# A change to a kernel

A Trainium2 kernel in Tile. Each change is traced through the code before it is run; then its result is given, and at the end why.

## The inputs

From the reference program:

~~~python
D_MODEL = 1024
BATCH = 1
SEQ = 256
DEPTH = 2
CHUNK = 64
N_EVEN = (DEPTH + 1) // 2
N_ODD = DEPTH // 2
EPS = 1e-6
NEG_INF = -1e30
FOX_HEADS = 8
FOX_HEAD_DIM = 64
FOX_WIDTH = FOX_HEADS * FOX_HEAD_DIM
Q_BLOCK = 2 * CHUNK
POOL_WINDOWS = (2, 4, 8, 16)
POOL_GROUPS = 4
POOL_GROUP_DIM = 128
POOL_WIDTH = POOL_GROUPS * POOL_GROUP_DIM
EVEN_IN_WIDTH = 3 * FOX_WIDTH + FOX_HEADS + POOL_WIDTH
EVEN_MIX_WIDTH = FOX_WIDTH + POOL_WIDTH
SSM_WIDTH = D_MODEL
SSM_GROUP = 16
SSM_GROUPS = SSM_WIDTH // SSM_GROUP
SSM_STATE = 64
DT_MIN = 1e-3
DT_MAX = 1e-1
D_FF = 2816
N_EXPERTS = 8
TOP_K = 2
kernel_name = "hybrid_fox_pool_s5_moe_trunk"
~~~

The reference program's inputs, by name, type and shape:

~~~text
x: float32 [1, 256, 1024]
even_mix_norm: float32 [1, 1024]
even_w_in: float32 [1, 1024, 2056]
even_b_forget: float32 [1, 8]
even_w_pool: float32 [1, 4, 128, 128]
even_pool_scale: float32 [1, 512]
even_w_out: float32 [1, 1024, 1024]
even_ffn_norm: float32 [1, 1024]
even_ffn_w1: float32 [1, 1024, 2816]
even_ffn_w3: float32 [1, 1024, 2816]
even_ffn_w2: float32 [1, 2816, 1024]
odd_mix_norm: float32 [1, 1024]
odd_w_in: float32 [1, 1024, 1024]
ssm_a_re: float32 [1, 64, 64]
ssm_a_im: float32 [1, 64, 64]
ssm_log_dt: float32 [1, 64]
ssm_b_re: float32 [1, 64, 64, 16]
ssm_b_im: float32 [1, 64, 64, 16]
ssm_c_re: float32 [1, 64, 16, 64]
ssm_c_im: float32 [1, 64, 16, 64]
ssm_d: float32 [1, 1024]
odd_w_glu_a: float32 [1, 1024, 1024]
odd_w_glu_b: float32 [1, 1024, 1024]
odd_moe_norm: float32 [1, 1024]
router_w: float32 [1, 1024, 8]
router_b: float32 [1, 8]
expert_w1: float32 [1, 8, 1024, 2816]
expert_w3: float32 [1, 8, 1024, 2816]
expert_w2: float32 [1, 8, 2816, 1024]
final_norm: float32 [1024]
~~~

## The kernel

This version passes the check below. Parts that the changes do not touch are left out, as marked.

~~~python
from contextlib import ExitStack
import concourse.bass as bass
from concourse import mybir
F32 = mybir.dt.float32
F32R = mybir.dt.float32r
BF16 = mybir.dt.bfloat16
I32 = mybir.dt.int32
U32 = mybir.dt.uint32
AF = mybir.ActivationFunctionType
OP = mybir.AluOpType
AX = mybir.AxisListType
PSUM = bass.MemoryType.PSUM
D = 1024
T = 256
KC = 8
DFF = 2816
NBLK = DFF // 256
NE = 8
EPS = 1e-6
NEG = -1e30
PI = 3.141592653589793
RND = 12582912.0
NPAR = 301
NR2 = 8
NF = 5
T_IN, T_OUT, T_FFN, T_ODD, T_GLU = 0, 8, 12, 45, 49
KW = (4, 2, 2, 3)
def trunk_kernel(tc, x, par, cb, w_pool, wt, we, final_norm, out):
    nc = tc.nc
    ve, sc, gp, pe = nc.vector, nc.scalar, nc.gpsimd, nc.tensor
    def ap(t, off, dims):
        return bass.AP(tensor=t.tensor, offset=t.offset + off, ap=dims)
    def f32(a):
        return a.bitcast(F32)
    def tpool(name, bufs=1, **kw):
        return tc.tile_pool(name=name, bufs=bufs, reuse_waits="tile", **kw)
    es = ExitStack()
    def pool(name, bufs=1, **kw):
        return es.enter_context(tpool(name, bufs, **kw))
    with es:
# ... lines 41 to 46 left out
        def ytile():
            return ps_y.tile([128, 512], F32, name="y", tag="y")
        def ptile():
            return ps_p.tile([128, 512], F32, name="p", tag="p")
        def ttile():
            return ps_t.tile([128, 512], F32, name="t", tag="t")
        def after(*ins):
            e = ExitStack()
            for i in ins:
                e.enter_context(tc.issue_after(i.ins))
            return e
        ring = {"pools": [rawp] * 3, "i": 0}
        def raw_tile():
            p = ring["pools"][ring["i"] % len(ring["pools"])]
            ring["i"] += 1
            return p.tile([128, 2048], F32, name="raw", tag="hl" if p is hip else "raw")
        def load(w, i):
            r = raw_tile()
            nc.sync.dma_start(out=r, in_=ap(w, i * 128 * 2048, [[2048, 128], [1, 2048]]))
            return r
        ring2 = {"pools": [hip] * 6, "i": 0}
        class Halves:
            def __init__(self):
                self.a = []
            def __getitem__(self, i):
                c = i[1]
                k = c.start // 1024
                return self.a[k][:, c.start - k * 1024:c.stop - k * 1024]
        def split(r, n=1):
            h, lo = Halves(), Halves()
            w = 1024 // n
            for k in range(2):
                p = ring2["pools"][ring2["i"] % len(ring2["pools"])]
                ring2["i"] += 1
                hl = p.tile([128, 2, 1024], F32R, name="hl", tag="hl")
# ... lines 82 to 89 left out
        def mm3(o, lh, ll, rh, rl, start, stop):
            pe.matmul(o, lh, rh, start=start, stop=False)
            pe.matmul(o, lh, rl, start=False, stop=False)
            pe.matmul(o, ll, rh, start=False, stop=stop)
        xt = const.tile([128, 2, D], F32, name="xt")
        for tb in range(2):
            nc.sync.dma_start(out=xt[:, tb], in_=ap(x, tb * 128 * D, [[D, 128], [1, D]]))
        pk = const.tile([128, NPAR], F32, name="pk")
# ... lines 98 to 102 left out
        ii = const.tile([128, 128], I32, name="ii")
        gp.iota(ii, pattern=[[1, 128]], base=0, channel_multiplier=-1)
        ident = const.tile([128, 128], F32, name="ident")
        iid = ve.tensor_scalar(ident, ii, 0.0, None, op0=OP.is_equal)
        mhalf = const.tile([128, 2], F32, name="mhalf")
        ve.memset(mhalf, -0.5)
        warm = const.tile([128, 2], F32, name="warm")
        def preload(func):
            return sc.activation(warm, mhalf, func)
        preload(AF.Exp)
        def keep_clock(n, *behind):
            with after(*behind):
                t = ttile()
                for _ in range(n):
                    pe.matmul(t[:, 0:128], ident, ident, start=True, stop=True)
        keep_clock(20)
        small = pool("small", bufs=1)
        def rms(src, junk):
            ssq = small.tile([128, 2], F32, name="ssq", tag="ssq")
            for tb in range(2):
                i0 = sc.activation(junk, src[:, tb], AF.Square, accum_out=ssq[:, tb:tb + 1])
            v = small.tile([128, 2], F32, name="v", tag="v")
            i1 = ve.tensor_scalar(v, ssq, 1.0 / D, EPS, op0=OP.mult, op1=OP.add)
            r = small.tile([128, 2], F32, name="r", tag="r")
            return r, (i0, i1, gp.tensor_tensor(r, v, mhalf, op=OP.pow))
        def rms1(src, junk):
            ssq = small.tile([128, 1], F32, name="ssq1", tag="ssq1")
            sc.activation(junk, src, AF.Square, accum_out=ssq)
            v = small.tile([128, 1], F32, name="v1", tag="v1")
            ve.tensor_scalar(v, ssq, 1.0 / D, EPS, op0=OP.mult, op1=OP.add)
            r = small.tile([128, 1], F32, name="r1", tag="r1")
            rms1.last = gp.tensor_tensor(r, v, mhalf[:, 0:1], op=OP.pow)
            return r
        def make_hT(src, gi, hh, hl, perm=False, tb_first=True, bank=ttile, parts=(0, 1)):
            for a in parts:
                for b in range(2):
# ... lines 139 to 159 left out
        mag = const.tile([128, 32], F32, name="mag")
        u = const.tile([128, 2, 32], F32, name="u")
        def s5_angles(q):
            dt = q.tile([128, 32], F32, name="dt")
            sc.activation(dt, prm[:, 2], AF.Exp)
            zr = q.tile([128, 32], F32, name="zr")
            ve.tensor_mul(zr, prm[:, 0], dt)
            sc.activation(mag, zr, AF.Exp)
            th_ = q.tile([128, 32], F32, name="th_")
            ve.tensor_mul(th_, prm[:, 1], dt)
            kk = q.tile([128, 32], F32, name="kk")
# ... lines 171 to 176 left out
            hpi = q.tile([128, 1], F32, name="hpi")
# ... lines 178 to 180 left out
        with ExitStack() as e0:
            a0 = e0.enter_context(tpool("a0", 1))
            ones = a0.tile([128, 256], F32, name="ones")
            ve.memset(ones, 1.0)
            sel_i = a0.tile([128, 4, 8], I32, name="sel_i")
            gp.iota(sel_i, pattern=[[-32, 4], [-1, 8]], base=0, channel_multiplier=1)
            sel = a0.tile([128, 4, 8], F32, name="sel")
            ve.tensor_scalar(sel, sel_i, 0.0, None, op0=OP.is_equal)
            asel = a0.tile([128, 4], F32, name="asel")
            ve.tensor_reduce(asel, sel, axis=AX.X, op=OP.add)
            a3 = a0.tile([128, 1], F32, name="a3")
            ve.tensor_add(a3, asel[:, 1:2], asel[:, 3:4])
            cneg = a0.tile([128, 4], F32, name="cneg")
            ve.tensor_scalar(cneg, asel, -1.0, None, op0=OP.mult)
            msel = a0.tile([128, 8], F32, name="msel")
            ve.tensor_add(msel, sel[:, 1], sel[:, 3])
            nsel = a0.tile([128, 8], F32, name="nsel")
            ve.tensor_add(nsel, sel[:, 0], sel[:, 2])
            mask = a0.tile([128, 4, 128], BF16, name="mask")
# ... lines 200 to 202 left out
            identb = a0.tile([128, 128], BF16, name="identb")
            ve.tensor_copy(identb, ident)
            cnt_i = a0.tile([128, 16], I32, name="cnt_i")
            gp.iota(cnt_i, pattern=[[1, 16]], base=1, channel_multiplier=0)
            invc = a0.tile([128, 4, 256], F32, name="invc")
# ... lines 208 to 211 left out
            wfh = a0.tile([128, 8, 4, 32], F32R, name="wfh")
            wfl = a0.tile([128, 8, 4, 32], F32R, name="wfl")
            gp.memset(f32(wfh[:]), 0.0)
            gp.memset(f32(wfl[:]), 0.0)
            xn = a0.tile([128, 2, D], F32, name="xn", tag="b8")
# ... lines 217 to 220 left out
            h0h = a0.tile([128, KC, T], F32R, name="h0h")
            h0l = a0.tile([128, KC, T], F32R, name="h0l")
# ... lines 223 to 244 left out
            z = a0.tile([128, 256], F32, name="z")
            ve.tensor_scalar(z, fgp[:, 0:256], bfg, None, op0=OP.add)
            az = a0.tile([128, 256], F32, name="az")
# ... lines 248 to 251 left out
            fc = a0.tile([128, 256], F32, name="fc")
            ve.tensor_tensor_scan(fc, ones, z, 0.0, op0=OP.mult, op1=OP.add)
            fh = a0.tile([128, 256], F32R, name="fh")
            sc.copy(fh, fc)
            fl = a0.tile([128, 256], F32, name="fl")
            ve.tensor_sub(fl, fc, f32(fh[:]))
            ft = a0.tile([128, 256], F32, name="ft")
            ve.tensor_scalar(ft, fl, asel[:, 2:3], a3, op0=OP.mult, op1=OP.add)
            fA = a0.tile([128, 256], F32R, name="fA")
            ve.scalar_tensor_tensor(fA, f32(fh[:]), asel[:, 0:1], ft, op0=OP.mult, op1=OP.add)
            fg = a0.tile([128, 256], F32, name="fg")
            ve.tensor_scalar(fg, fl, cneg[:, 3:4], None, op0=OP.mult)
            ve.scalar_tensor_tensor(fg, f32(fh[:]), cneg[:, 1:2], fg, op0=OP.mult, op1=OP.add)
            fB = a0.tile([128, 8, 256], F32R, name="fB")
# ... lines 266 to 269 left out
            wpl = a0.tile([128, 4, 128], F32, name="wpl")
            nc.sync.dma_start(out=wpl, in_=ap(w_pool, 0, [[128, 128], [128 * 128, 4], [1, 128]]))
            pABC = a0.tile([128, 3, 4, 272], F32, name="pABC", tag="b12")
# ... lines 273 to 280 left out
            pl = a0.tile([128, 4, 256], F32, name="pl")
# ... lines 282 to 284 left out
            mh = a0.tile([128, KC, T], F32R, name="mh")
            ml = a0.tile([128, KC, T], F32R, name="ml")
            qz = a0.tile([128, 8, 256], F32, name="qz")
            with after(rms1.last):
                gp.memset(qz, 0.0)
            kT = a0.tile([128, 4, 256], F32, name="kT")
            vs = a0.tile([128, 2, 512], F32, name="vs")
# ... lines 292 to 327 left out
            mx = a0.tile([128, 2, 8], F32, name="mx")
            sm = a0.tile([128, 2, 8], F32, name="sm")
            pT = a0.tile([128, 8, 3, 128], F32, name="pT", tag="b12")
            pS = [a0.tile([128, 8, 128], F32, name="pS0"), a0.tile([128, 8, 256], F32, name="pS1", tag="b8")]
# ... lines 332 to 397 left out
        def ffn_in(A, hh, hl, ntb, rs, ru):
            gs = []
            for tb in range(ntb):
# ... lines 401 to 408 left out
                g1 = gu[0].tile([128, 256], F32, name="g1", tag="g1")
# ... lines 410 to 413 left out
        def ffn_T(gs):
            ntb = len(gs)
            w = 128 * ntb
            t = ttile()
            v = t[:, 0:2 * w].rearrange("p (f t) -> p f t", f=2)
            for f in range(2):
                for tb in range(ntb):
                    i0 = pe.transpose(v[:, f, tb * 128:(tb + 1) * 128], gs[tb][:, f * 128:(f + 1) * 128], ident)
            th = gu[0].tile([128, 2, w], F32R, name="th", tag=f"th{ntb}", bufs=2)
            tl = gu[0].tile([128, 2, w], F32R, name="tl", tag=f"tl{ntb}", bufs=2)
            ffn_T.last = i0, sc.copy(th, v), ve.tensor_sub(tl, v, f32(th[:]))
            return th, tl
        def ffn_out(ys, th, tl, B, first, last, fs=(0, 1), tbs=None):
            h, lo = B
            n = len(ys)
# ... lines 429 to 441 left out
        def cmul(e, o_r, o_i, a_r, a_i, b_r, b_i, t1, t2):
            e.tensor_mul(t1, a_i, b_i)
            e.tensor_mul(t2, a_i, b_r)
            e.tensor_mul(o_r, a_r, b_r)
            e.tensor_mul(o_i, a_r, b_i)
            e.tensor_sub(o_r, o_r, t1)
            e.tensor_add(o_i, o_i, t2)
        def unit(e, v, t1, t2):
            e.tensor_mul(t1, v[:, 0], v[:, 0])
            e.tensor_mul(t2, v[:, 1], v[:, 1])
            e.tensor_add(t1, t1, t2)
            e.tensor_scalar(t1, t1, -0.5, 1.5, op0=OP.mult, op1=OP.add)
            e.tensor_mul(v[:, 0], v[:, 0], t1)
            e.tensor_mul(v[:, 1], v[:, 1], t1)
        def square(e, o, v, t1, t2):
            e.tensor_mul(t1, v[:, 1], v[:, 1])
            e.tensor_mul(o[:, 1], v[:, 0], v[:, 1])
            e.tensor_mul(o[:, 0], v[:, 0], v[:, 0])
            e.tensor_sub(o[:, 0], o[:, 0], t1)
            e.tensor_add(o[:, 1], o[:, 1], o[:, 1])
            unit(e, o, t1, t2)
        s5 = ExitStack()
        s5p = s5.enter_context(tpool("s5p", 1))
        with ExitStack() as e1:
            f1 = e1.enter_context(tpool("f1", 1))
            gu[0] = e1.enter_context(tpool("gu", 2))
            h1h = f1.tile([128, KC, T], F32R, name="h1h")
            h1l = f1.tile([128, KC, T], F32R, name="h1l")
            la = make_hT(xt, 1, h1h, h1l)
            junk = f1.tile([128, D], BF16, name="junk")
            with after(*la):
                r1, (rsq, rv, rpow) = rms(xt, junk)
            W1 = s5p.tile([128, 32, 2, 64], F32, name="W1")
            Wu = s5p.tile([128, 32, 2, 5, 16], F32, name="Wu")
            TT = s5p.tile([128, 32, 4, 16], F32, name="TT")
            m4 = s5p.tile([128, 32], F32, name="m4")
            cm = s5p.tile([128, 2], F32, name="cm")
            rmk = s5p.tile([128, 2], F32, name="rmk")
            gp.memset(TT, 0.0)
            NP = 8
            def bc(a, n=16):
                return a.unsqueeze(2).to_broadcast([128, a.shape[1], n])
            def prep():
                with ExitStack() as e2:
                    q = e2.enter_context(tpool("q", 1))
                    usq = q.tile([128, 6, 2, 32], F32, name="usq")
                    with ExitStack() as e3:
                        qq = e3.enter_context(tpool("qq", 1))
                        CB = qq.tile([128, 4, 32, 16], F32, name="CB")
                        nc.sync.dma_start(out=CB, in_=ap(cb, 0, [[2048, 128], [1, 2048]]))
                        def sml(name, n=1):
                            return qq.tile([128, n, 32] if n > 1 else [128, 32], F32, name=name)
# ... lines 494 to 496 left out
                        e32 = qq.tile([128, 32], F32, name="e32")
                        ve.tensor_reduce(e32, ident.rearrange("p (b c) -> p c b", b=4), axis=AX.X, op=OP.add)
                        ve.tensor_reduce(rmk, e32.rearrange("p (g h) -> p g h", g=2), axis=AX.X, op=OP.add)
                        e16 = qq.tile([128, 16], F32, name="e16")
# ... lines 501 to 504 left out
                        pw = qq.tile([128, 5, 2, 32], F32, name="pw")
# ... lines 506 to 529 left out
                        bb = qq.tile([128, 2, 32, 16], F32, name="bb")
                        bt1 = qq.tile([128, NP, 4, 16], F32, name="bt1")
                        bt2 = qq.tile([128, NP, 4, 16], F32, name="bt2")
                        f1_, f2_ = (t.rearrange("p a b c -> p (a b) c") for t in (bt1, bt2))
                        cmul(gp, bb[:, 0], bb[:, 1], bc(cf[:, 0]), bc(cf[:, 1]), CB[:, 2], CB[:, 3], f1_, f2_)
                        td = qq.tile([128, 32, 16], F32, name="td")
# ... lines 536 to 562 left out
                        def consume(c0, V):
                            cs = slice(c0, c0 + NP)
                            Vd = qq.tile([128, NP, 2, 4, 2, 16], F32, name="Vd")
                            Bm = qq.tile([128, NP, 2, 2, 16], F32, name="Bm")
# ... lines 567 to 591 left out
                        V = [qq.tile([128, 2, NP, 4, 16], F32, name=f"V{i}") for i in range(2)]
# ... lines 593 to 606 left out
                    rc = tab.tile([128, 32, 64], F32, name="rc", tag="t0")
                    rs_ = tab.tile([128, 32, 64], F32, name="rs_", tag="t1")
                    U = tab.tile([128, 32, 2, 32], F32, name="U", tag="t2")
                    tabs.extend((tab, rc, rs_, U))
                    qt = e2.enter_context(tpool("qt", 1))
                    tb1 = qt.tile([128, 32, 32], F32, name="tb1")
                    tb2 = qt.tile([128, 32, 32], F32, name="tb2")
# ... lines 614 to 627 left out
            for b in range(NBLK):
                with after(*((rsq, rv) if b == 1 else ())):
                    A = [split(load(wt, T_FFN + 3 * b + s)) for s in range(2)]
# ... lines 631 to 633 left out
                if prev is not None:
                    B = split(load(wt, T_FFN + 3 * b - 1))
# ... lines 636 to 652 left out
            h2h = f4.tile([128, KC, T], F32R, name="h2h")
            h2l = f4.tile([128, KC, T], F32R, name="h2l")
            def add(tb):
                for nb in range(2):
                    o = xt[:, tb, nb * 512:nb * 512 + 512]
                    ve.tensor_add(o, o, ys[tb][nb])
            B = split(load(wt, T_FFN + 3 * NBLK - 1))
# ... lines 660 to 673 left out
        dec = [f3a.tile([128, 4, 64], F32, name=f"dec{i}", bufs=1) for i in range(2)]
        for d_ in dec:
            gp.memset(d_[:, :, 0:1], 0.0)
        def s5_in(gI):
            P4 = slice(4 * gI, 4 * gI + 4)
            u4v = U[:, P4].rearrange("p a b c -> p a (b c)")
            um = f3a.tile([128, 2, 4, 64], F32, name="um", tag="um")
# ... lines 681 to 693 left out
            t1 = f3a.tile([128, 2, 4, 64], F32, name="t1", tag="t1")
            t2 = f3a.tile([128, 2, 4, 64], F32, name="t2", tag="t2")
            ve.tensor_mul(t1, ev, cb_)
            ve.tensor_mul(t2, ev, sb_)
            ep = f3a.tile([128, 2, 256], F32, name="ep", tag="ep")
# ... lines 699 to 704 left out
            t3 = f3a.tile([128, 2, 4, 64], F32, name="t3", tag="t1")
            t4 = f3a.tile([128, 2, 4, 64], F32, name="t4", tag="t2")
            ve.tensor_mul(t3, zv, cb_)
            ve.tensor_mul(t4, zv, sb_)
            xs = f3a.tile([128, 2, 4, 64], F32, name="xs", tag="xs")
# ... lines 710 to 713 left out
        with e5:
            identp = f4.tile([128, 4, 32], F32, name="identp")
            ve.tensor_copy(identp, ident.rearrange("p (c j) -> p j c", j=4))
            uu = f4.tile([128, 2, D], F32, name="uu")
# ... lines 718 to 720 left out
            r2p = f4.tile([128, 2], F32, name="r2p")
            ins = []
            for nb in range(2):
                W = W0
                if nb:
                    with after(*la):
                        W = [split(load(wt, T_ODD + 2 * nb + s)) for s in range(2)]
# ... lines 728 to 747 left out
        gh = gpool.tile([128, KC, T], F32R, name="gh")
        gl = gpool.tile([128, KC, T], F32R, name="gl")
        with ExitStack() as e4:
            f3 = e4.enter_context(tpool("f3", 1))
            def s5_mm(gI, um, xs):
                P4 = slice(4 * gI, 4 * gI + 4)
                w3 = (f3 if gI % 2 else f3a).tile([128, 8, 4, 2, 16], F32, name="w3", tag="w3", bufs=1)
# ... lines 755 to 765 left out
                gg = f3.tile([64, 4, 4, 32], F32, name="gg", tag="gg", bufs=2)
# ... lines 767 to 769 left out
            def s5_T(gI, gg):
                t = ttile()
                for j in range(4):
                    pe.transpose(t[:, j * 64:(j + 1) * 64], gg[:, j].rearrange("p a n -> p (a n)"), ident[0:64, 0:64])
                tv = t[:, 0:256].rearrange("p (j c) -> p j c", j=4)
                hv = gh[:, gI].rearrange("p (c j) -> p j c", j=4)
                lv = gl[:, gI].rearrange("p (c j) -> p j c", j=4)
                sc.copy(hv, tv)
                ve.tensor_sub(lv, tv, f32(hv))
            def glu(bk, W, kc, tb=(0, 1)):
                h, lo = W
                k = kc % 4
                for b in tb:
                    sl = slice(b * 128, b * 128 + 128)
                    mm3(bk[b], gh[:, kc, sl], gl[:, kc, sl], h[:, k * 512:(k + 1) * 512],
                        lo[:, k * 512:(k + 1) * 512], kc == 0, kc == 7)
            def glu_out(bk, nb, sgp):
                for tb in range(2):
                    sg = sgp.tile([128, 512], F32, name="sg", tag="sg")
                    sc.activation(sg, bk[0][tb], AF.Sigmoid)
                    ve.tensor_mul(sg, bk[1][tb], sg)
                    o = xt[:, tb, nb * 512:nb * 512 + 512]
                    ve.tensor_add(o, o, sg)
            def glu0(kc):
                if kc % 4 == 0:
                    glu0.W = [split(load(wt, T_GLU + 2 * wi + kc // 4)) for wi in range(2)]
                if kc == 0:
                    glu0.bk = [[ytile(), ytile()] for _ in range(2)]
                for wi in range(2):
                    glu(glu0.bk[wi], glu0.W[wi], kc)
# ... lines 800 to 812 left out
        upp = rt.tile([128, 128], BF16, name="upp")
        ve.tensor_scalar(upp, ii, 0.0, None, op0=OP.is_gt)
        onb = rt.tile([128, 128], BF16, name="onb")
        ve.memset(onb, 1.0)
        rw = rt.tile([128, KC, NE], F32, name="rw")
        for kc in range(KC):
            ve.tensor_scalar(rw[:, kc], rw0[:, kc], gcol[:, 24 + kc:25 + kc], None, op0=OP.mult)
        ssq = rt.tile([128, 5], F32, name="ssq")
        v = rt.tile([128, 2], F32, name="v")
        r3 = rt.tile([128, 2], F32, name="r3")
# ... lines 823 to 825 left out
        ioSi = rq.tile([128, 128], I32, name="ioSi", tag="sq")
        gp.iota(ioSi, pattern=[[1, 128]], base=0, channel_multiplier=0)
        ioS = rt.tile([128, 128], F32, name="ioS")
        ve.tensor_copy(ioS, ioSi)
        def route_T(tb, c0, n, i):
            src = xt[:, tb, c0 * 128:(c0 + n) * 128]
            t = ttile()
            for k in range(n):
                pe.transpose(t[:, k * 128:(k + 1) * 128], src[:, k * 128:(k + 1) * 128], ident)
            hT = rq.tile([128, 4, 128], F32, name="hT", tag="hT", bufs=2)
            ve.tensor_copy(hT[:, 0:n], t[:, 0:n * 128].rearrange("p (k t) -> p k t", k=n))
            junk = rq.tile([128, 512], BF16, name="sq", tag="sq")
            sc.activation(junk[:, 0:n * 128], src, AF.Square, accum_out=ssq[:, i:i + 1])
            return hT
        def route_mm(tb, c0, n, hT):
            for k in range(n):
                i = pe.matmul(lps[tb][:, 0:NE], hT[:, k], rw[:, c0 + k], start=c0 + k == 0, stop=c0 + k == KC - 1)
            return i
        xh = tab.tile([128, 2, D], F32R, name="xh", tag="t0")
        xl = tab.tile([128, 2, D], F32R, name="xl", tag="t1")
        def xsplit(e, tb, c0):
            cs = slice(c0 * 128, c0 * 128 + 512)
            sc.copy(xh[:, tb, cs], xt[:, tb, cs])
            e.tensor_sub(xl[:, tb, cs], xt[:, tb, cs], f32(xh[:, tb, cs]))
        def ssum(o, i, n, add):
            ve.scalar_tensor_tensor(o, ssq[:, i:i + n], 1.0 / D, add, op0=OP.mult, op1=OP.add)
        bk = [[ytile(), ytile()] for _ in range(2)]
        for s in range(2):
            W = split(load(wt, T_GLU + 4 + s))
# ... lines 855 to 857 left out
        for tb in range(2):
# ... lines 859 to 861 left out
        W = [split(load(wt, T_GLU + 6 + s)) for s in range(2)]
        ring["pools"] = [raw2] * NR2 + [rawp] * 3 + [hip] * 6
        ring["i"] = 0
        for tb in range(2):
            xsplit(ve, tb, 0)
        for tb in range(2):
            sg = rq.tile([128, 512], F32, name="sg", tag=f"sg{tb}")
# ... lines 869 to 897 left out
        moe2 = pool("moe2", bufs=2)
        rows = pool("rows")
        gu[0] = pool("gu2")
        f6 = rt
        lg = f6.tile([128, 2, NE], F32, name="lg")
        m8 = f6.tile([128, 2, 8], F32, name="m8")
        oh = f6.tile([128, 2, 2, NE], F32, name="oh")
        mskb = f6.tile([128, 2, NE], BF16, name="mskb")
        big = f6.tile([128, 2, NE], F32, name="big")
        for tb in range(2):
# ... lines 908 to 910 left out
            i8 = f6.tile([128, 8], U32, name=f"i8{tb}")
            ve.max_index(i8, m8[:, tb], lg[:, tb])
            idf = f6.tile([128, 2], F32, name=f"idf{tb}")
# ... lines 914 to 926 left out
        rank = rt.tile([128, 2, NE], F32, name="rank")
        ve.tensor_add(rank, big, t[:, 0:16].rearrange("p (a b) -> p a b", a=2))
        cmx = f6.tile([128, NE], F32, name="cmx")
        sc.copy(cmx, t[:, 16:24])
        rg = rt.tile([128, 2, 1 + NE], F32, name="rg")
        ve.tensor_copy(rg[:, :, 0], r3)
        def gates():
            gt = f6.tile([128, 2, 2], F32, name="gt")
# ... lines 935 to 947 left out
        order = [0, 7, 1, 2, 6, 3, 4, 5]
        def room(p):
            return 64 if p <= NF else 128
        def most(p):
            return min(T, 2 * T // (NE - p)) if p else T
        rankp = rt.tile([128, 2, NE], F32, name="rankp")
        rgp = rt.tile([128, 2, 1 + NE], F32, name="rgp")
        permi = rt.tile([128, NE], I32, name="permi")
        over = rt.tile([128, NE + 1], I32, name="over")
        def by_count():
            N = NE - 1
            key = f6.tile([128, N], F32, name="key")
            io1 = ioS[:, 1:NE]
            ve.scalar_tensor_tensor(key, cmx[:, 1:NE], 8.0, io1, op0=OP.mult, op1=OP.add)
            less = f6.tile([128, N, N], F32, name="less")
            ve.tensor_tensor(less, key.unsqueeze(1).to_broadcast([128, N, N]),
                             key.unsqueeze(2).to_broadcast([128, N, N]), op=OP.is_lt)
            pos = f6.tile([128, N], F32, name="pos")
            ve.tensor_reduce(pos, less, axis=AX.X, op=OP.add)
            sel = f6.tile([128, N, N], F32, name="selp")
            ve.tensor_tensor(sel, ioS[:, 0:N].unsqueeze(2).to_broadcast([128, N, N]),
                             pos.unsqueeze(1).to_broadcast([128, N, N]), op=OP.is_equal)
            tmp = f6.tile([128, N, N], F32, name="tmpp")
            num = f6.tile([128, 2, NE], F32, name="num")
            for i, s in enumerate((io1, cmx[:, 1:NE])):
                ve.tensor_tensor(tmp, sel, s.unsqueeze(1).to_broadcast([128, N, N]), op=OP.mult)
                ve.tensor_reduce(num[:, i, 1:NE], tmp, axis=AX.X, op=OP.add)
            ve.tensor_copy(permi[:, 1:NE], num[:, 0, 1:NE])
            for tb in range(2):
                for s, d in ((rank[:, tb, 1:NE], rankp[:, tb, 1:NE]), (rg[:, tb, 2:], rgp[:, tb, 2:])):
                    ve.tensor_tensor(tmp, sel, s.unsqueeze(1).to_broadcast([128, N, N]), op=OP.mult)
                    ve.tensor_reduce(d, tmp, axis=AX.X, op=OP.add)
            ve.tensor_copy(num[:, 1, 0:1], cmx[:, 0:1])
            ov = f6.tile([128, NE + 1], F32, name="ov")
            for c0, c1 in ((0, 1 + NF), (1 + NF, NE)):
                ve.tensor_scalar(ov[:, c0:c1], num[:, 1, c0:c1], -float(room(c0)), 0.0, op0=OP.add, op1=OP.max)
            ve.tensor_reduce(ov[:, NE:], ov[:, 0:NE], axis=AX.X, op=OP.max)
            ve.tensor_copy(over, ov)
        we4 = we.rearrange("(e i) p f -> e i p f", e=NE)
        class Weights:
            def __init__(self, p):
                self.p = p
                if p:
                    self.r = nc.values_load(permi[0:1, p:p + 1], engines=[mybir.EngineType.SP], min_val=0, max_val=NE - 1,
                                            skip_runtime_bounds_check_because="the number of an expert")
            def load(self, i):
                if self.p == 0:
                    return load(we, i)
                r = raw_tile()
                nc.sync.dma_start(out=r, in_=we4[bass.ds(self.r, 1), i].rearrange("a p f -> (a p) f"))
                return r
        class Rows:
            def __init__(self, ps, w, off=0):
                self.w, self.n = w, len(ps)
                rk, self.rg = (rankp, rgp) if ps[0] else (rank, rg)
                self.ps = ps
                r = 128 // w
                self.P = rows.tile([128, 2, self.n, r, w], F32R, name="P", tag=f"P{w}")
                for i, p in enumerate(ps):
                    for tb in range(2):
                        ve.tensor_scalar(self.P[:, tb, i], ioS[:, 0:w].unsqueeze(1).to_broadcast([128, r, w]),
                                         float(off), rk[:, tb, p:p + 1], op0=OP.add, op1=OP.is_equal)
                self.x = rows.tile([128, KC, self.n * w], F32, name="x", tag=f"x{w}")
                self.rs = rows.tile([128, self.n, 2], F32, name="rs", tag=f"rs{w}")
            def gather(self):
                N = self.n * self.w
                m = 512 // N
                for j in range(0, KC, m):
                    t = (ttile, ptile)[j // m % 2]()
                    kv = []
                    for k in range(min(m, KC - j)):
                        kc = j + k
                        v = t[:, k * N:k * N + N]
                        o = v.rearrange("p (e s) -> p e s", s=self.w)
                        for i, x_ in enumerate((xh, xl)):
                            for tb in range(2):
                                pe.matmul(o, x_[:, tb, kc * 128:kc * 128 + 128], self.P[:, tb, :, 0],
                                          start=i + tb == 0, stop=i + tb == 2)
                        kv.append((kc, gcol[:, 24 + kc:25 + kc], v))
                    for kc, g, v in kv:
                        if kc % 2:
                            ve.tensor_scalar(self.x[:, kc], v, g, None, op0=OP.mult)
                        else:
                            sc.activation(self.x[:, kc], v, AF.Copy, scale=g)
                return self
            def scale(self):
                t = ttile()
                for i, p in enumerate(self.ps):
                    for tb in range(2):
                        pe.matmul(t[:, 2 * i:2 * i + 2], f32(self.P[:, tb, i]).rearrange("p a b -> p (a b)"),
                                  self.rg[:, tb, 0:2 + p:1 + p], start=tb == 0, stop=tb == 1)
                ve.tensor_copy(self.rs, t[:, 0:2 * self.n].rearrange("p (a b) -> p a b", b=2))
                return self
            def lhs(self, i, kc):
                return self.x[:, kc, i * self.w:i * self.w + self.w]
        def moe_in(A, R, i, between):
# ... lines 1044 to 1046 left out
            for s in range(2):
# ... lines 1048 to 1051 left out
                for k in range(4):
# ... lines 1053 to 1055 left out
                    else:
                        v = A[s].rearrange("p (k w f) -> p k w f", k=4, w=2)
                        for h in range(2):
                            mm = pe.matmul(p[64 * h:64 * h + 64, 0:256].rearrange("p (w f) -> p w f", w=2),
                                           R.lhs(i, kc), v[:, k, :, h * 128:h * 128 + 128], start=kc == 0, stop=kc == 7)
            if done is not None:
                done.close()
            moe_in.last = mm
            g1 = gu[0].tile([128, 256], F32, name="g1", tag="g1")[:, 0:n]
            sc.activation(g1, p[:, 0:n], AF.Silu, scale=R.rs[:, i, 0:1])
            ve.scalar_tensor_tensor(g1, p[:, n:2 * n], R.rs[:, i, 1:2], g1, op0=OP.mult, op1=OP.mult)
            return g1
        def moe_T(g1):
            n = g1.shape[1]
            t = ttile()
            for f in range(n // 128):
                moe_T.last = pe.transpose(t[:, f * 128:(f + 1) * 128], g1[:, f * 128:(f + 1) * 128], ident)
            h = gu[0].tile([128, 256], F32, name="hT", tag="hT", bufs=2)[:, 0:n]
            sc.copy(h, t[:, 0:n])
            return h
        def moe_out(ys, h, B, R, first, last):
            w = R.w
            for f in range(2):
                for nb in range(2):
                    c = f * D + nb * 512
                    o = ys[nb] if w == 128 else ys[0][64 * nb:64 * nb + 64]
                    pe.matmul(o, h[:, f * w:f * w + w], B[:, c:c + 512], start=first and f == 0, stop=last and f == 1)
        def to_tokens(o, tb, nb, last):
            xo = xt[:, tb, nb * 512:nb * 512 + 512]
            ve.tensor_add(xo, xo, o)
        def scatter(R, i, ys, acc, first, last):
            t = ttile()
            PT = moe2.tile([128, 2, 128], F32, name="PT", tag="PT", bufs=1)
            for tb in range(2):
                pe.transpose(t[:, tb * 128:(tb + 1) * 128], f32(R.P[:, tb, i]).rearrange("p a b -> p (a b)"), ident)
            sc.copy(PT.rearrange("p a b -> p (a b)"), t[:, 0:256])
            yf = tab.tile([128, 2, 512], F32, name="yf", tag="t2")
            if len(ys) == 1:
                sc.copy(yf[:, 0, 0:256], ys[0][:, 0:256])
                ve.tensor_copy(yf[:, 0, 256:512], ys[0][:, 256:512])
            else:
                sc.copy(yf[:, 0], ys[0])
                ve.tensor_copy(yf[:, 1], ys[1])
            o1 = [ttile(), ttile()]
            for tb, os, st, sp in ((0, acc, first, last), (1, o1, True, True)):
                for nb in range(2):
                    if len(ys) == 1:
                        r = slice(64 * nb, 64 * nb + 64)
                        pe.matmul(os[nb], PT[r, tb], yf[r, 0], start=st, stop=sp)
                    else:
                        pe.matmul(os[nb], PT[:, tb], yf[:, nb], start=st, stop=sp)
            for tb, os in ((0, acc), (1, o1))[1 - last:]:
                for nb in range(2):
                    to_tokens(os[nb], tb, nb, last)
        def final():
            fnb = raw_tile()[:, 0:D]
            nc.sync.dma_start(out=fnb, in_=ap(final_norm, 0, [[0, 128], [1, D]]))
            oo = raw_tile().rearrange("p (a b) -> p a b", a=2)
            junk = raw_tile()
            def norm():
                fs = small.tile([128, 2, 2], F32, name="fs", tag="fs")
                fr = small.tile([128, 2], F32, name="fr", tag="fr")
                ve.memset(fr, EPS)
                def part(tb, nb):
                    sc.activation(junk[:, 0:512], xt[:, tb, nb * 512:nb * 512 + 512], AF.Square,
                                  accum_out=fs[:, tb, nb:nb + 1])
                    r = fr[:, tb:tb + 1]
                    ve.scalar_tensor_tensor(r, fs[:, tb, nb:nb + 1], 1.0 / D, r, op0=OP.mult, op1=OP.add)
                    if nb:
                        gp.tensor_tensor(r, r, mhalf[:, 0:1], op=OP.pow)
                def gain(tb, nb):
                    cs = slice(nb * 512, nb * 512 + 512)
                    ve.tensor_mul(oo[:, tb, cs], xt[:, tb, cs], fnb[:, cs])
                def store(tb):
                    for nb in range(2):
                        o = oo[:, tb, nb * 512:nb * 512 + 512]
                        r = fr[:, tb:tb + 1]
                        if nb:
                            sc.activation(o, o, AF.Copy, scale=r)
                        else:
                            ve.tensor_scalar(o, o, r, None, op0=OP.mult)
                        nc.sync.dma_start(out=ap(out, tb * 128 * D + nb * 512, [[D, 128], [1, 512]]), in_=o)
                for nb in range(2):
                    for tb in (0, 1):
                        part(tb, nb)
                for tb in (0, 1):
                    for nb in range(2):
                        gain(tb, nb)
                    store(tb)
            return norm
        def experts(todo, at, final_load=None):
            acc = [ytile(), ytile()]
            prev = None
            def turn(st, behind):
                with after(behind):
                    st["h"] = moe_T(st["g"])
                return moe_T.last
            def tail(st, B=None):
                n, b, h, ys, R, i, W = (st[k] for k in ("n", "b", "h", "ys", "R", "i", "W"))
                end = b == NBLK - 1
                moe_out(ys, h, B or W.load(b * 3 + 2), R, b == 0, end)
                if end:
                    scatter(R, i, ys, acc, n == 0, n == len(todo) - 1)
            for n, p in enumerate(todo):
                W = Weights(p)
                for b in range(NBLK):
                    A = [W.load(b * 3 + s) for s in range(2)]
                    if b == 0:
                        R, i = at(p)
                    g1 = moe_in(A, R, i, lambda mm: prev and turn(prev, mm))
                    if prev is not None:
                        with after(moe_in.last):
                            tail(prev)
                    if b == 0:
                        ys = [ytile() for _ in range(R.w // 64)]
                    prev = dict(n=n, b=b, g=g1, ys=ys, R=R, i=i, W=W)
                    ahead(n, b)
            turn(prev, moe_in.last)
            return prev, tail
        held = {}
        def at(p):
            R = held[p]
            return R, R.ps.index(p)
        def hold(ps, w):
            R = Rows(ps, w).gather()
            if ps[0] == 0:
                gates()
            R.scale()
            held.update({p: R for p in ps})
        def ahead(n, b):
            if (n, b) == (0, 1):
                by_count()
            if (n, b) == (0, NBLK - 3):
                hold(list(range(NF + 1, NE)), 128)
            if (n, b) == (1, NBLK - 3):
                hold(list(range(1, NF + 1)), 64)
        hold([0], 64)
        prev, tail = experts(order, at)
        B = prev["W"].load((NBLK - 1) * 3 + 2)
        norm = final()
        tail(prev, B)
        norm()
        def count(i):
            return nc.values_load(over[0:1, i:i + 1], min_val=0, max_val=T,
                                  skip_runtime_bounds_check_because="a count of T tokens at most")
        def ahead(n, b):
            pass
        with tc.If(count(NE) > 0):
            for p in order:
                for k in range(0, most(p) - room(p), 128):
                    with tc.If(count(p) > k):
                        R = Rows([p], 128, room(p) + k).gather().scale()
                        prev, tail = experts([p], lambda p: (R, 0))
                        tail(prev)
            final()()
_INS = ["x", "par", "cb", "w_pool", "wt", "we", "final_norm"]
def pack(a):
    import numpy as np
    a = {k: np.asarray(v) for k, v in a.items()}
    def cols(w):
        return w.reshape(2, 4, 128, 512).transpose(0, 2, 1, 3).reshape(2, 128, 2048)
    def pairs(w1, w3, w2):
        n = w1.shape[0]
        t = np.empty((n, NBLK, 3, 128, 2048), w1.dtype)
        v = t[:, :, 0:2].reshape(n, NBLK, 2, 128, 4, 2, 256)
        for i, w in enumerate((w1, w3)):
            v[:, :, :, :, :, i] = w.reshape(n, 2, 4, 128, NBLK, 256).transpose(0, 4, 1, 3, 2, 5)
        t[:, :, 0:2] = v.reshape(n, NBLK, 2, 128, 2048)
        t[:, :, 2] = w2.reshape(n, NBLK, 2, 128, D).transpose(0, 1, 3, 2, 4).reshape(n, NBLK, 128, 2048)
        return t.reshape(n * NBLK * 3, 128, 2048)
    w_in, w_out, w_odd = a["even_w_in"][0], a["even_w_out"][0], a["odd_w_in"][0]
    ga, gb = a["odd_w_glu_a"][0], a["odd_w_glu_b"][0]
    halves = (slice(0, 512), slice(512, 1024))
    wt = np.concatenate(
        [cols(w_in[:, c:c + 512]) for c in (1544, 0, 512, 1024)]
        + [cols(w_out[:, h]) for h in halves]
        + [pairs(a["even_ffn_w1"], a["even_ffn_w3"], a["even_ffn_w2"])]
        + [cols(w_odd[:, h]) for h in halves]
        + [cols(w[:, h]) for h in halves for w in (gb, ga)])
    we = pairs(a["expert_w1"][0], a["expert_w3"][0], a["expert_w2"][0])
    par = np.zeros((128, NPAR), np.float32)
    par[:, 0:36] = np.concatenate([a[k].reshape(-1, 128) for k in (
        "even_mix_norm", "even_ffn_norm", "odd_mix_norm", "odd_moe_norm", "even_pool_scale")]).T
    par[:, 36].reshape(4, 32)[:, 0:8] = a["even_b_forget"]
    par[:, 37:69] = a["ssm_a_re"].reshape(32, 128).T
    par[:, 69:101] = a["ssm_a_im"].reshape(32, 128).T
    par[:, 101:133] = np.repeat(a["ssm_log_dt"].reshape(32, 2), 64, axis=1).T
    par[:, 133:165] = np.tile(a["ssm_d"].reshape(32, 32).T, (4, 1))
    par[:, 165:173] = a["router_b"]
    par[:, 173:237] = w_in[:, 1536:1544].reshape(8, 128, 8).transpose(1, 0, 2).reshape(128, 64)
    par[:, 237:301] = a["router_w"][0].reshape(8, 128, 8).transpose(1, 0, 2).reshape(128, 64)
    cb = np.empty((128, 4, 32, 16), np.float32)
    for i, k in enumerate(("ssm_c_re", "ssm_c_im")):
        cb[:, i] = a[k].reshape(32, 2, 16, 64).transpose(1, 3, 0, 2).reshape(128, 32, 16)
    for i, k in enumerate(("ssm_b_re", "ssm_b_im")):
        cb[:, 2 + i] = a[k].reshape(32, 128, 16).transpose(1, 0, 2)
    return {"x": a["x"], "par": par, "cb": cb, "w_pool": a["even_w_pool"], "wt": wt, "we": we,
            "final_norm": a["final_norm"]}
def kernel(**inputs):
# ... lines 1255 to 1261 left out
    for name in _INS:
        a = _np.ascontiguousarray(packed[name])
        arrays[f"in_{name}_dram"] = a
        args.append(nc.dram_tensor(f"in_{name}_dram", a.shape, mybir.dt.from_np(a.dtype), kind="ExternalInput").ap())
    o = nc.dram_tensor("out_0_dram", (1, T, D), F32, kind="ExternalOutput").ap()
# ... lines 1267 to 1271 left out
~~~

## The check

Each version is built for the chip and then run in the instruction-level simulator with its race detector on. The run must end, and the outputs must be finite and agree with the reference within bounds. A version can fail by a data race, a semaphore race, a deadlock, NaN or inf, wrong values, a read of memory that it has not written, or a refusal by the build. The simulator fills memory that was never written with NaN and refuses most reads of bytes that still belong to an earlier tile. Tile gives a tile its slot at its first write; tiles of one tag take their slots in the order in which the code first writes them, while other ready work may be reordered; a deadlock over slots is found when the kernel is built.

## Change 1, to the kernel above

~~~diff
--- before.py
+++ after.py
@@ -945,7 +945,7 @@
                 ve.scalar_tensor_tensor(comb, oh[:, tb, 1], gt[:, tb, 1:2], comb, op0=OP.mult, op1=OP.add)
                 ve.tensor_scalar(comb, comb, r3[:, tb:tb + 1], None, op0=OP.mult)
             ve.tensor_copy(rgp[:, :, 0], r3)
-        order = [0, 7, 1, 2, 6, 3, 4, 5]
+        order = [0, 1, 7, 2, 3, 6, 4, 5]
         def room(p):
             return 64 if p <= NF else 128
         def most(p):
@@ -1001,14 +1001,15 @@
                 self.w, self.n = w, len(ps)
                 rk, self.rg = (rankp, rgp) if ps[0] else (rank, rg)
                 self.ps = ps
+                self.tag = f"{w}_{len(ps)}" if w == 64 else "128"
                 r = 128 // w
-                self.P = rows.tile([128, 2, self.n, r, w], F32R, name="P", tag=f"P{w}")
+                self.P = rows.tile([128, 2, self.n, r, w], F32R, name="P", tag=f"P{self.tag}")
                 for i, p in enumerate(ps):
                     for tb in range(2):
                         ve.tensor_scalar(self.P[:, tb, i], ioS[:, 0:w].unsqueeze(1).to_broadcast([128, r, w]),
                                          float(off), rk[:, tb, p:p + 1], op0=OP.add, op1=OP.is_equal)
-                self.x = rows.tile([128, KC, self.n * w], F32, name="x", tag=f"x{w}")
-                self.rs = rows.tile([128, self.n, 2], F32, name="rs", tag=f"rs{w}")
+                self.x = rows.tile([128, KC, self.n * w], F32, name="x", tag=f"x{self.tag}")
+                self.rs = rows.tile([128, self.n, 2], F32, name="rs", tag=f"rs{self.tag}")
             def gather(self):
                 N = self.n * self.w
                 m = 512 // N
@@ -1080,15 +1081,19 @@
                     c = f * D + nb * 512
                     o = ys[nb] if w == 128 else ys[0][64 * nb:64 * nb + 64]
                     pe.matmul(o, h[:, f * w:f * w + w], B[:, c:c + 512], start=first and f == 0, stop=last and f == 1)
-        def to_tokens(o, tb, nb, last):
-            xo = xt[:, tb, nb * 512:nb * 512 + 512]
-            ve.tensor_add(xo, xo, o)
-        def scatter(R, i, ys, acc, first, last):
+        def slots_T(R, i):
             t = ttile()
-            PT = moe2.tile([128, 2, 128], F32, name="PT", tag="PT", bufs=1)
+            PT = moe2.tile([128, 2, 128], F32, name="PT", tag="PT")
             for tb in range(2):
                 pe.transpose(t[:, tb * 128:(tb + 1) * 128], f32(R.P[:, tb, i]).rearrange("p a b -> p (a b)"), ident)
             sc.copy(PT.rearrange("p a b -> p (a b)"), t[:, 0:256])
+            return PT
+        def residual(os, tb):
+            for nb in range(2):
+                pe.matmul(os[nb], ident, xt[:, tb, nb * 512:nb * 512 + 512], start=True, stop=False)
+            return os
+        def scatter(PT, ys, acc, o1):
+            last = o1 is not None
             yf = tab.tile([128, 2, 512], F32, name="yf", tag="t2")
             if len(ys) == 1:
                 sc.copy(yf[:, 0, 0:256], ys[0][:, 0:256])
@@ -1096,55 +1101,55 @@
             else:
                 sc.copy(yf[:, 0], ys[0])
                 ve.tensor_copy(yf[:, 1], ys[1])
-            o1 = [ttile(), ttile()]
-            for tb, os, st, sp in ((0, acc, first, last), (1, o1, True, True)):
+            o1 = o1 or [ttile(), ttile()]
+            for tb, os in ((0, acc), (1, o1)):
                 for nb in range(2):
                     if len(ys) == 1:
                         r = slice(64 * nb, 64 * nb + 64)
-                        pe.matmul(os[nb], PT[r, tb], yf[r, 0], start=st, stop=sp)
+                        lhs, rhs = PT[r, tb], yf[r, 0]
                     else:
-                        pe.matmul(os[nb], PT[:, tb], yf[:, nb], start=st, stop=sp)
-            for tb, os in ((0, acc), (1, o1))[1 - last:]:
+                        lhs, rhs = PT[:, tb], yf[:, nb]
+                    pe.matmul(os[nb], lhs, rhs, start=tb == 1 and not last, stop=tb == 1 or last)
+            if not last:
                 for nb in range(2):
-                    to_tokens(os[nb], tb, nb, last)
+                    xo = xt[:, 1, nb * 512:nb * 512 + 512]
+                    ve.tensor_add(xo, xo, o1[nb])
         def final():
             fnb = raw_tile()[:, 0:D]
             nc.sync.dma_start(out=fnb, in_=ap(final_norm, 0, [[0, 128], [1, D]]))
             oo = raw_tile().rearrange("p (a b) -> p a b", a=2)
             junk = raw_tile()
-            def norm():
+            def norm(src):
                 fs = small.tile([128, 2, 2], F32, name="fs", tag="fs")
                 fr = small.tile([128, 2], F32, name="fr", tag="fr")
-                ve.memset(fr, EPS)
-                def part(tb, nb):
-                    sc.activation(junk[:, 0:512], xt[:, tb, nb * 512:nb * 512 + 512], AF.Square,
-                                  accum_out=fs[:, tb, nb:nb + 1])
+                for tb in range(2):
+                    for nb in range(2):
+                        sc.activation(junk[:, 0:512], src(tb, nb), AF.Square, accum_out=fs[:, tb, nb:nb + 1])
+                def rsqrt(tb):
                     r = fr[:, tb:tb + 1]
-                    ve.scalar_tensor_tensor(r, fs[:, tb, nb:nb + 1], 1.0 / D, r, op0=OP.mult, op1=OP.add)
-                    if nb:
-                        gp.tensor_tensor(r, r, mhalf[:, 0:1], op=OP.pow)
-                def gain(tb, nb):
+                    ve.tensor_scalar(r, fs[:, tb, 0:1], fs[:, tb, 1:2], 1.0 / D, op0=OP.add, op1=OP.mult)
+                    ve.tensor_scalar(r, r, EPS, None, op0=OP.add)
+                    gp.tensor_tensor(r, r, mhalf[:, 0:1], op=OP.pow)
+                def store(q, tb, nb):
+                    q.dma_start(out=ap(out, tb * 128 * D + nb * 512, [[D, 128], [1, 512]]),
+                                in_=oo[:, tb, nb * 512:nb * 512 + 512])
+                for nb in range(2):
                     cs = slice(nb * 512, nb * 512 + 512)
-                    ve.tensor_mul(oo[:, tb, cs], xt[:, tb, cs], fnb[:, cs])
-                def store(tb):
-                    for nb in range(2):
-                        o = oo[:, tb, nb * 512:nb * 512 + 512]
-                        r = fr[:, tb:tb + 1]
-                        if nb:
-                            sc.activation(o, o, AF.Copy, scale=r)
-                        else:
-                            ve.tensor_scalar(o, o, r, None, op0=OP.mult)
-                        nc.sync.dma_start(out=ap(out, tb * 128 * D + nb * 512, [[D, 128], [1, 512]]), in_=o)
+                    ve.tensor_mul(oo[:, 1, cs], src(1, nb), fnb[:, cs])
+                rsqrt(0)
+                rsqrt(1)
                 for nb in range(2):
-                    for tb in (0, 1):
-                        part(tb, nb)
-                for tb in (0, 1):
-                    for nb in range(2):
-                        gain(tb, nb)
-                    store(tb)
+                    cs = slice(nb * 512, nb * 512 + 512)
+                    ve.scalar_tensor_tensor(oo[:, 0, cs], src(0, nb), fr[:, 0:1], fnb[:, cs], op0=OP.mult, op1=OP.mult)
+                    store(nc.sync, 0, nb)
+                for nb in range(2):
+                    cs = slice(nb * 512, nb * 512 + 512)
+                    sc.activation(oo[:, 1, cs], oo[:, 1, cs], AF.Copy, scale=fr[:, 1:2])
+                    store(nc.scalar, 1, nb)
             return norm
-        def experts(todo, at, final_load=None):
-            acc = [ytile(), ytile()]
+        def experts(todo, at):
+            acc = residual([ytile(), ytile()], 0)
+            o1 = []
             prev = None
             def turn(st, behind):
                 with after(behind):
@@ -1155,7 +1160,7 @@
                 end = b == NBLK - 1
                 moe_out(ys, h, B or W.load(b * 3 + 2), R, b == 0, end)
                 if end:
-                    scatter(R, i, ys, acc, n == 0, n == len(todo) - 1)
+                    scatter(st["PT"], ys, acc, o1 if n == len(todo) - 1 else None)
             for n, p in enumerate(todo):
                 W = Weights(p)
                 for b in range(NBLK):
@@ -1167,11 +1172,15 @@
                         with after(moe_in.last):
                             tail(prev)
                     if b == 0:
+                        PT = None
                         ys = [ytile() for _ in range(R.w // 64)]
-                    prev = dict(n=n, b=b, g=g1, ys=ys, R=R, i=i, W=W)
+                    prev = dict(n=n, b=b, g=g1, ys=ys, R=R, i=i, W=W, PT=PT)
+                    if b == NBLK - 2:
+                        PT = slots_T(R, i)
                     ahead(n, b)
             turn(prev, moe_in.last)
-            return prev, tail
+            o1 += residual([ttile(), ttile()], 1)
+            return prev, tail, [acc, o1]
         held = {}
         def at(p):
             R = held[p]
@@ -1186,28 +1195,34 @@
             if (n, b) == (0, 1):
                 by_count()
             if (n, b) == (0, NBLK - 3):
+                hold(list(range(1, NF + 1)), 64)
+            if (n, b) == (1, NBLK - 3):
                 hold(list(range(NF + 1, NE)), 128)
-            if (n, b) == (1, NBLK - 3):
-                hold(list(range(1, NF + 1)), 64)
         hold([0], 64)
-        prev, tail = experts(order, at)
+        prev, tail, sums = experts(order, at)
         B = prev["W"].load((NBLK - 1) * 3 + 2)
         norm = final()
         tail(prev, B)
-        norm()
+        norm(lambda tb, nb: sums[tb][nb])
         def count(i):
             return nc.values_load(over[0:1, i:i + 1], min_val=0, max_val=T,
                                   skip_runtime_bounds_check_because="a count of T tokens at most")
         def ahead(n, b):
             pass
+        def keep(sums):
+            for tb in range(2):
+                for nb in range(2):
+                    ve.tensor_copy(xt[:, tb, nb * 512:nb * 512 + 512], sums[tb][nb])
+        keep(sums)
         with tc.If(count(NE) > 0):
             for p in order:
                 for k in range(0, most(p) - room(p), 128):
                     with tc.If(count(p) > k):
                         R = Rows([p], 128, room(p) + k).gather().scale()
-                        prev, tail = experts([p], lambda p: (R, 0))
+                        prev, tail, sums = experts([p], lambda p: (R, 0))
                         tail(prev)
-            final()()
+                        keep(sums)
+            final()(lambda tb, nb: xt[:, tb, nb * 512:nb * 512 + 512])
 _INS = ["x", "par", "cb", "w_pool", "wt", "we", "final_norm"]
 def pack(a):
     import numpy as np
~~~

### Trace

1. Hunks in order.
- `order` becomes `[0, 1, 7, 2, 3, 6, 4, 5]`.
- `Rows` gets tags `64_1`, `64_5` and `128` for `P`, `x`, `rs`.
- `to_tokens` goes. `slots_T` makes `PT` (tag "PT", now the pool's `bufs=2`), and `residual` writes `ident * xt` into two banks with start=True.
- `scatter` takes `PT` and `o1`; its flags change and only block 1 is added to `xt` before the last expert.
- `norm(src)` reads its source through a function (PSUM on the main path), has new statistics, and stores block 1 from `nc.scalar`.
- `experts` seeds `acc` at entry and `o1` at the end, and returns the sums.
- The two `hold` calls swap times. `keep` copies the sums to `xt`.

2. Order against holds. At n=0, b=1 `by_count()` writes `rankp`, `rgp[:, :, 1:]` and `permi`. At (0, 8) `hold([1..5], 64)` fills `held`. At n=1, b=0 `at(1)` finds it. At (1, 8) `hold([6,7], 128)` runs, and n=2 asks for 7. The last is p=5, i=4. Every key exists before its lookup, and `Weights(1)` loads `permi` after `by_count`.

3. Is expert 0's row tile overwritten by the earlier hold? At (0, 8) expert 0 still reads `R.x` for b=9 and 10, and one shared slot would make a wait whose release lies later in the code. The tag `f"{w}_{len(ps)}"` gives 64_1 and 64_5 separate slots. Overflow's `Rows([p], 128, ...)` shares "128" with the n=2 tile, and its last main reader is expert 6, written before it. The slots do not cross.

4. Space. The 64_1 tiles add P 2*1*2*64*4 = 1024 bytes, x 8*64*4 = 2048, rs 8 before padding; PT's second slot adds 2*128*4 = 1024. That is about 4.1 KiB. The pools' total cannot be formed, since several tile lines are left out; some risk stays.

5. PT's lifetime, by hand. n=0, b=0 sets PT=None. At b=9 `prev` takes None first, then `PT = slots_T(R, i)`. At b=10 `prev` takes the tile. At n=1, b=0 `tail(prev)` runs with b=10 in the dict, before `PT = None`. The next PT is written at n=1, b=9. For the last expert the b=10 dict reaches the outer `tail(prev, B)`. A None never reaches `scatter`, because only `end` calls it.

6. Accumulation flags. `acc` starts at n=0 through `residual`, start=True, stop=False, one matmul per bank covering 128 partitions by 512 columns. Then `start=tb == 1 and not last` is False for tb=0 on every expert, and stop is True only when last. A non-final block 1 uses fresh `o1` with start and stop True, as one matmul per bank. In the last, `o1` was started by `residual`, so start=False adds and stop is True. The Trainium skill (PSUM) says a first_mm clears the bits of its whole bank; no other group shares these banks, as each y or t tile is a full 512-column bank.

7. Could row tiles collide in a bank? Expert 0 writes `acc[1]` with rows 64..127, after the full 128-row identity matmul into the same bank. The skill forbids concurrent writes from different row tiles of one tiling mode. Per `acc` or `o1` tile there is only one 64-row position (nb=0 rows 0..63, nb=1 rows 64..127); a 128-row matmul spans all row groups, so it conflicts with the 64-row one in the array rather than running beside it, and the skill says matmuls start and complete in program order. No pair of distinct small row tiles meets in one `acc` or `o1` tile.

8. Is block 0 or 1 counted twice or lost? `xt[:, 0]` is now read once into `acc` and no longer changed until `keep`. `xt[:, 1]` takes seven DVE additions for n=0..6; the seventh is traced in `tail` at n=7, b=0, and `o1 += residual(..., 1)` reads it after the loop. The last contribution lands on that in PSUM. Both sums are complete.
In Python, `o1 +=` extends the list that `tail` closes over, so the later call sees two tiles and `last` is True.

9. PSUM slots: can the early `acc` starve `ys`? `glu0.bk` plainly holds four y tiles at once, so at least four exist. `acc` holds 2; 64-wide experts use 1; experts 7 and 6 use 2. Expert 1's `ys` is read in `tail` at n=2, b=0, and expert 7's is first written at b=1. So 2+2 fits. The residual into `acc` needs the final `xt[:, 0]`, which also means the glu banks of block 0 have been read.
For t tiles: the final `moe_T` tile is released by its `sc.copy`, then the two `o1` tiles are written. `moe_out` and the final `scatter` take no other t tile, since PT is ready; the old scatter also held two. `slots_T` at b=9 takes one and frees it on a copy. The next t writes, in the If, follow `norm` and `keep`. No cycle appears; `moe_in`'s left-out lines are not guessed at.

10. `norm` operands. ACT Square reads a PSUM bank and writes SBUF. `ve.tensor_mul(oo, src, fnb)` and the `scalar_tensor_tensor` have one PSUM tensor input each, the limit in the skill; `fr[:, 0:1]` is a pointer scalar. `tensor_scalar` with `fs[:, tb, 1:2]` and 1.0/D computes (a+b)/D; EPS is added next, then pow -0.5 on GPSIMD, SBUF only. `fr` is fully written before each read, so dropping the memset exposes nothing. Block 0 gets src*r*gain, block 1 (src*gain)*r: the same formula.
ACT and DVE both read these banks, and colliding reads are an error. Tile serializes any same-bank pair of two engines within a tensor, so they are ordered, as are the matmuls' stop and the first read.

11. Stores. Block 1 leaves from ACT's queue, a legal HWDGE issuer, after its Copy wrote `oo`; Tile inserts the wait. An overflow run rewrites `out` from the same engine per block. Queue order alone would not order the two writes; Tile's tracking of dependencies does that.

12. Overflow path. `keep(sums)` writes both blocks of `xt` before the If. Each inner `experts([p], ...)` seeds both blocks from `xt`, adds one expert, and `keep` writes back; `final()` reads `xt`. With todo of one, n=0 is last, so `o1` is set. The lambda has two arguments, as `norm` calls it. `xh`, `xl` remain the split of the original rows.

13. Precision. The identity is fp32 and `xt` fp32, the operand type of the existing `PT`/`yf` matmuls. Adding contributions in another order changes only rounding.

14. Weighing. No fault follows from the printed lines. The riskiest new access is `norm` reading live PSUM sums after the final matmuls, closed by `stop=tb == 1 or last` and Tile's bank ordering. The unformed space total and the unseen bufs of the t pool are the residual doubts. The forecast is a pass.

Verdict before the run: it passes the check (chance of passing: 83 in 100).

### Result

The version passed the check. It also gave the right result on a Trainium2 chip.

## Why change 1 passed

A near version deadlocked:

~~~text
DeadlockException: Deadlock detected!
Tile t_7366 (needed by I-7360, BassTileConditionalBlock from kernel.py::1220) is waiting for a slot of tag 't' (without tag= or offset=, a tile's tag is its name) of pool 'pst' (bufs=2); all of that tag's slots are held by t_7298, t_7299.
If the tiles on a line above must be live at the same time, raise bufs= for their tag or give some of them another tag.
  line 1282, in kernel: with _tile.TileContext(nc) as tc:
~~~

From that version to this one:

~~~diff
--- before.py
+++ after.py
@@ -1214,6 +1214,6 @@
                 for nb in range(2):
                     ve.tensor_copy(xt[:, tb, nb * 512:nb * 512 + 512], sums[tb][nb])
+        keep(sums)
         with tc.If(count(NE) > 0):
-            keep(sums)
             for p in order:
                 for k in range(0, most(p) - room(p), 128):
~~~

The change could most easily have broken on the lifetime of the two `t` tiles that hold the final block 1 sums. `o1 += residual([ttile(), ttile()], 1)` fills them, and they stay live until their last read. Per the message, tag `t` of pool `pst` has only two slots.

In this version `keep(sums)` stands before `with tc.If(count(NE) > 0):`. It copies all four sums to `xt`, so both slots come free before the conditional begins.

The near version ran `keep(sums)` as the first line inside the If. The message says that `t_7366`, needed by a `BassTileConditionalBlock`, waits for a `t` slot while `t_7298` and `t_7299` hold both. The two holders are the `o1` pair. The message does not name their lines, but the versions differ only in where `keep(sums)` stands, the `o1` pair are the only `t` tiles it reads, and moving it removed the deadlock.

The rule comes from the message together with the language rule that Tile schedules an `If` as one unit: a tile written before an `If` and used inside it keeps its slot until that `If` ends, so a conditional block inside it that needs the slot cannot start. The gather in the overflow path calls `ttile()`, so it needs such a slot. The old kernel was protected because `to_tokens` read `o1` inside the last `scatter`, before the If. The near version was refused at build, so nothing reached a chip.

The trace in hindsight. Steps 9 and 12 decided it: "The next t writes, in the If, follow `norm` and `keep`" is the right order. The reason was only half given, since the trace never stated that an `If` is scheduled as a unit or that two slots exist.

Step 2 is false in "`rgp[:, :, 1:]`": `by_count` writes `rgp[:, tb, 2:]`. Column 1 stays unwritten and unread, as `scale` takes columns 0 and 1+p with p at least 1.

Step 4 is false in "about 4.1 KiB": 1024+2048+8+1024 is 4104 bytes, 4.0 KiB.

Steps 4 and 9 rested on left-out pool lines and `moe_in`. The pass settles the space and slot doubts; the chip also gave the right result.

To carry over. When a change keeps PSUM tiles live longer up to a `tc.If`, check that their last reader stands before the conditional if the block needs slots of the same tag and those tiles leave too few of them free.
